# A change to a kernel

A Trainium2 kernel in raw Bass. Each change is traced through the code before it is run; then its result is given, and at the end why.

## The inputs

From the reference program:

~~~python
D_MODEL = 1024
BATCH = 1
SEQ = 256
DEPTH = 2
EPS = 1e-6
CHUNK = 128
RET_HEADS = 4
RET_DK = 256
RET_DV = 512
RET_QK = RET_HEADS * RET_DK
RET_V = RET_HEADS * RET_DV
ROPE_BASE = 10000.0
SSD_INNER = 2 * D_MODEL
SSD_HEADDIM = 64
SSD_HEADS = SSD_INNER // SSD_HEADDIM
SSD_GROUPS = 4
SSD_HPG = SSD_HEADS // SSD_GROUPS
SSD_STATE = 128
SSD_CONV = 4
SSD_BC = SSD_GROUPS * SSD_STATE
SSD_CONV_CH = SSD_INNER + 2 * SSD_BC
D_FF = -(-8 * D_MODEL // (3 * 256)) * 256
IN_SIZES = (RET_QK, RET_QK, RET_V, RET_V, SSD_INNER, SSD_CONV_CH, SSD_HEADS, D_MODEL, D_MODEL)
D_IN = sum(IN_SIZES)
GRID_W = 64
CTX_LEN = 256
N_HEADS = 8
Q_LORA = 256
KV_LORA = 128
QK_NOPE = 64
QK_ROPE = 32
V_HEAD = 64
ATT_WIDTH = N_HEADS * V_HEAD
ATT_SCALE = (QK_NOPE + QK_ROPE) ** -0.5
Q_BLOCK = 128
FOURIER_WIDTH = 256
POOL_WINDOWS = (2, 4, 8, 16)
POOL_GROUP = 64
POOL_WIDTH = POOL_GROUP * len(POOL_WINDOWS)
N_BRANCH = 3
PEER_HEADS = 8
N_KEYS = 128
N_EXPERTS = N_KEYS * N_KEYS
def setup_inputs(seed=0):
    out = dict(first_inputs(seed))
    for name, value in second_inputs(seed + 1).items():
        if name != "x":
            out[name + "_2"] = value
    return out
def setup_inputs(seed=0):
    import zlib
    import numpy as np
    out = dict(_drawn_inputs(seed))
    spreads = {}
    factors = {'d_skip': 4.579,
     'ssd_norm_w': 3.056,
     'ctx_2': 3.904,
     'b_mod_2': 3.782,
     'norm1_g_2': 6.611,
     'norm2_g_2': 35.968,
     'b_gate_2': 8.0,
     'q_norm_g_2': 8.0,
     'kv_norm_g_2': 8.0,
     'pool_scale_2': 8.0,
     'final_g_2': 8.335}
    for name, (base, spread) in spreads.items():
        noise = np.random.default_rng([zlib.crc32(name.encode()), seed]).standard_normal(out[name].shape)
        drawn = base * np.exp(spread * noise) if base else spread * noise
        out[name] = __import__('jax').numpy.asarray(drawn.astype(out[name].dtype))
    for name, factor in factors.items():
        out[name] = (out[name] * factor).astype(out[name].dtype)
    return out
~~~

## The kernel

This version passes the check below. Parts that the changes do not touch are left out, as marked.

~~~python
from contextlib import ExitStack
from itertools import chain
import concourse.bass as bass
from concourse import mybir
import numpy as np
P = 128
EPS = 1e-6
F32 = mybir.dt.float32
U32 = mybir.dt.uint32
ALU = mybir.AluOpType
# ... lines 11 to 17 stand in the diff
GELU_C = 0.7978845608028654
def bc(ap, n):
# ... lines 20 to 26 left out
        self.base, self.start, self.size, self.at = base, start, size, 0
    def get(self, n, shape=None, parts=P):
        assert self.at + n <= self.size, (self.at, n, self.size)
        o = self.start + self.at
        self.at += n
        ap = self.base[0:parts, o:o + n]
        if shape is not None and len(shape) == 2:
            ap = ap.rearrange("p (a b) -> p a b", a=shape[0])
        elif shape is not None and len(shape) == 3:
            ap = ap.rearrange("p (a b c) -> p a b c", a=shape[0], b=shape[1])
        return ap
class Slot:
    def __init__(self, ap, sem=None):
        self.ap, self.sem, self.count, self.freed = ap, sem, 0, None
# ... lines 41 to 43 left out
        self.slot, self.ap, self.before = slot, slot.ap, slot.freed
        slot.freed = "held"
# ... lines 46 to 49 left out
        self.slot.freed = token
class Ring:
    def __init__(self, slots):
        self.slots, self.at = slots, 0
    def take(self):
        s = self.slots[self.at % len(self.slots)]
        self.at += 1
        return Turn(s)
# ... lines 58 to 61 left out
    def __init__(self, bank, full=True):
        self.ap = bank.ap
        self.before = (bank.free_sem, bank.frees) if bank.frees else None
        bank.frees += 1
        self.free = (bank.free_sem, bank.frees)
# ... lines 67 to 71 left out
        self.banks, self.at = banks, 0
    def take(self, full=True):
        b = self.banks[self.at % len(self.banks)]
        self.at += 1
        return Use(b, full)
class Rstd:
    def __init__(self, sm, n, at, mul, add, before, ss, var, done):
        self.sm, self.n, self.at, self.mul, self.add = sm, n, at, mul, add
# ... lines 80 to 86 stand in the diff
        self.nc, self.t, self.out, self.ctx = nc, t, out, ctx
        self.items, self.sems, self.counts = [], {}, {}
        self.mods = nc.dram_tensor("mods", [2, 2, 6, 1024], F32, kind="Internal").ap()
        self.big = ctx.enter_context(nc.sbuf_tensor("big", [P, BIG_N], F32))
        aps = [ctx.enter_context(nc.psum_tensor(f"bank{i}", [P, 512], F32))[:, :] for i in range(8)]
        self.bank = [Bank(a, self.sem(f"full{i}"), self.sem(f"free{i}")) for i, a in enumerate(aps)]
        whole = Arena(self.big, 0, BIG_N)
        self.ident = whole.get(128)
        self.umask = whole.get(128)
        self.ones = whole.get(128)
        self.masks = self.big[:, 128:384]
# ... lines 98 to 103 stand in the diff
        self.VC = whole.get(1024, (2, 512))
        self.small = whole.get(64)
        self.smallb = whole.get(64)
        self.A0 = whole.at
        self.B0 = self.A0 + A_SIZE
        self.col, self.row = {}, {}
# ... lines 110 to 121 left out
    def sem(self, name):
        if name not in self.sems:
            self.sems[name] = self.ctx.enter_context(self.nc.semaphore(name))
        return self.sems[name]
    def tick(self, name, by=1):
        self.counts[name] = self.counts.get(name, 0) + by
        return (self.sem(name), self.counts[name])
    def put(self, kind, **args):
        self.items.append((kind, args))
    def load(self, ring, src, n):
        w = ring.take()
        w.dst, w.src = w.ap[:, 0:n], src
        return w
    def rstd_of(self, sm, at, mul, add):
        key = "a" if sm is self.small else "b"
        r = Rstd(sm, 1, at, mul, add, self.stat_end.get(key), self.tick("squares_done"), self.tick("var_done"),
                 self.tick("rstd_done"))
        self.stat_end[key] = r.var
        return r
    def rstd(self, sm, n, mul, add, apart=False):
        key = "a" if sm is self.small else "b"
        before, rs = self.stat_end.get(key), []
        for at in range(n if apart else 1):
# ... lines 145 to 151 left out
        self.pa, self.py, self.pa2, self.pb = rings
        self.px, self.ps = Banks(self.bank[0:6]), Banks(self.bank[6:8])
        self.put("consts")
        ar = Arena(self.big, self.A0, BIG_N - self.A0)
# ... lines 156 to 196 left out
    def context_stream(self):
        ar = Arena(self.big, self.B0, BIG_N - self.B0)
        few = [Slot(ar.get(2048), self.sem(f"wb{i}")) for i in range(2)]
        mark = ar.at
        yield from self.modulation(self.pb, few, ar)
        ar.at = mark
        self.put("context_in")
        yield "pace", PACES[1]
        yield from self.mix_phase(self.pb, Ring(few), self.smallb, ar, 0, self.C, 1, False)
        yield "pace", PACES[2]
        yield from self.peer_c(self.pb, Ring(few), self.smallb, self.B0 + mark, BIG_N - self.B0 - mark, 9, 0, self.C)
    def context_keys(self):
        ar = Arena(self.big, BIG_N - SIDE, SIDE)
# ... lines 210 to 216 stand in the diff
    def first_block(self):
        put, tick, t = self.put, self.tick, self.t
        sm, X = self.small, self.X
        ar = Arena(self.big, self.A0, A_SIZE)
        hT = ar.get(2048, (8, 256))
        wr = Ring([Slot(ar.get(2048), self.sem(f"wa{i}")) for i in range(3)])
        mem = [ar.get(2048) for _ in range(2)]
        tok1, tok2 = [Ring([Slot(by2(m[:, 1024 * i:1024 * i + 1024])) for i in range(2)]) for m in mem]
        wt = [Slot(m, self.sem(f"wt{i}")) for i, m in enumerate(mem)]
        area = ar.get(6144, (24, 256))
        qk, YT = area[:, 16:24, :], area[:, 0:16, :]
        MT = ar.get(2048, (8, 256))
# ... lines 229 to 237 left out
        early, late = [m.rearrange("p a b -> p (a b)")[:, 0:2048].rearrange("p (t d) -> p t d", t=2) for m in (area, MT)]
        self.x_ok = self.x_ok0 = tick("d_x", 16)
# ... lines 240 to 247 left out
        def turn(tt, hn, r, ready, scale):
            us = [self.pa2.take() for _ in range(2)]
            put("row_turn", src=hn[:, tt, :], dst=hT[:, :, tt * P:(tt + 1) * P], us=us, ready=ready, scale=scale, r=r)
            return us[1].free
        rs = [stats(tt, early) for tt in range(2)]
# ... lines 253 to 255 left out
        for tt in range(2):
            hT_ok = turn(tt, early, None if tt else rs[0], hs[tt], self.col[0, "nmix"])
            yield 1.5
        for l in range(2):
# ... lines 260 to 416 left out
            def merge(first, y_ok, rest, l=l):
                sigs = []
                for i in range(5):
# ... lines 420 to 432 left out
                    for m in range(2):
# ... lines 434 to 440 left out
                        put("branch_out", ws=[w], u=u, YT=YT, ready=y_ok if n == 0 else [], sig=s.ap[:, m, :], s_ok=s_ok,
                            MT=MT[:, n, :], c=c, done=self.mt_ok)
# ... lines 443 to 502 left out
            r0 = stats(0, late)
# ... lines 504 to 507 left out
            if l == 0:
                for s in tok1.slots + tok2.slots:
                    s.freed = us[3].full
                wr = Ring([wa[0], wa[1], wa[2]])
# ... lines 512 to 519 left out
                hT_ok = turn(1, late, r1, h1, self.col[1, "nmix"])
# ... lines 521 to 526 left out
        self.first_r = stats(0, late)
        put("ffn_add", us=us[2:4], X=X[:, 1, :])
        self.x_ok = us[3].free
        self.x_ok = full_rows(1, stats(1, late))
        yield 10
    def modulation(self, banks, few, ar):
        put, tick, t = self.put, self.tick, self.t
        c2, c3 = ar.get(16), ar.get(16)
        bm = Ring([Slot(ar.get(512), self.sem(f"d_bm{i}")) for i in range(2)])
        wr = Ring([Slot(ap, self.sem(f"wm{i}")) for i, ap in enumerate([w.ap for w in few] + [ar.get(2048) for _ in range(5)])])
# ... lines 537 to 547 stand in the diff
                s, b, u = st.take(), self.load(bm, t["bmod"][l, part], 512), banks.take(full=False)
                put("mod_bias", ws=[b])
                for k in range(8):
                    while srcs and len(coming) < 4:
                        coming.append(self.load(wr, srcs.pop(0), 2048))
                        put("mod_weights", w=coming[-1])
                    w = coming.pop(0)
# ... lines 555 to 561 stand in the diff
                put("mod_add", u=u, b=b, s=s, summed=done)
                b.free(u.free)
                turn = (3 * l + part) % 2
# ... lines 565 to 573 stand in the diff
        self.c_ok, self.b_free = u.free, [u.free]
# ... lines 575 to 610 stand in the diff
        parts = [banks.take() for _ in range(2)]
        self.put("low_rank", ws=ws, wt=wt, hT=hT, ready=ready, n=n, u=u, tmp=tmp, dst=dst, gcols=gcols, r=r, parts=parts,
# ... lines 613 to 615 left out
    def keys_values(self, banks, wr, sm, ar, l, hT, hT_ok, K, Vv, cs):
        put, tick, t = self.put, self.tick, self.t
# ... lines 618 to 628 left out
        else:
            r = tick("key_copied")
            put("key_roped", wt=wt, hT=hT, u=u, K=K, rt=rt, cs=cs, u2=banks.take(),
                turned=tick("key_turned"), done=r)
        yield
        w = self.load(wr, t["wukv"][l], 1024)
        ku = [banks.take() for _ in range(4)]
        vu = [banks.take() for _ in range(2)]
        w.free(vu[1].full)
# ... lines 638 to 649 stand in the diff
        attT = ar.get(1024, (4, 256))
        early = rope_on
        wide = rope_on and l == 1
# ... lines 653 to 662 left out
        Q = ar.get(2048, (8, 256), parts=96)
# ... lines 664 to 758 left out
        MT = ar.get(2048, (8, 256))
        m2 = ar.get(1024)
        mixed = None
        for c in range(4):
# ... lines 763 to 774 left out
            put("mix", ws=[w], us=us, srcs=((attT, 0, 4), (fT, 4, 2), (pyT, 6, 2)), sgs=sgs, ty=ty,
                MT=MT[:, 2 * c:2 * c + 2, :], done=mixed, ready=[got["aT"], got["f_ok"], got["py_ok"]] if c == 0 else [])
# ... lines 777 to 790 left out
    def routing(self, ar, b2, wr, sm, l, vec, hT, hT_ok, keys, keys_ok, iot, iot_ok, tvs, gat, eix, qts, GH):
        put, tick, t = self.put, self.tick, self.t
# ... lines 793 to 798 left out
        def rank(tt, h, sc, sc_ok, held=None):
# ... lines 800 to 828 left out
        def score(i):
            u, qt = asked[i]
            v, sc = b2.take(), SC0.take()
# ... lines 832 to 835 left out
        def ranks():
            for tt in range(2):
                for h in range(8):
                    sc, ok = scores[h]
# ... lines 840 to 842 left out
        def route():
# ... lines 844 to 853 left out
    def peer_queries(self, banks, sm, start, size, l, X, vec, ready, indices):
        put, tick, t = self.put, self.tick, self.t
        ar = Arena(self.big, start, size)
        h2 = ar.get(2048, (2, 1024))
# ... lines 858 to 860 left out
        gl = ar.get(128 if vec else 32)
        iot_ok = tick("d_iota_c" if vec else "d_iota_x", 16)
        put("load_iota", dst=iot, done=iot_ok, before=[ready])
# ... lines 864 to 880 stand in the diff
        yield from route()
        yield "pace", PACES[3]
        ar.at = mark
        rr = Ring([Slot(ar.get(1024), self.sem(f"row{i}")) for i in range(gslots)])
# ... lines 885 to 887 left out
        for n, (kind, tt, k) in enumerate(steps):
# ... lines 889 to 913 left out
        self.c_ok, self.b_free = end, [end]
    def peer_x(self, banks, sm, start, size, l, X, side, spare, last):
        put, tick, t = self.put, self.tick, self.t
        wr = Ring(self.wx[:3])
# ... lines 918 to 920 left out
        ar, mark, h2, act, gat, eix, gl, hT, hT_ok, keys, rest = got
# ... lines 922 to 924 left out
        qts = Ring([Slot(both[:, 512 * i:512 * i + 512].rearrange("p (a n) -> p a n", a=2)) for i in range(2)])
        tvs = [ar.get(128, (8, 16)) for _ in range(2)]
# ... lines 927 to 944 stand in the diff
            s = Slot(ap, self.sem(f"pair{len(pairs)}"))
# ... lines 946 to 959 stand in the diff
        ahead, nxt, batch, pending = [], [0], [], []
        def fetch_ahead():
            while nxt[0] < len(steps) and free:
# ... lines 963 to 971 left out
        def rows_up(tt, rows, args):
            ok = tick("act_done")
# ... lines 974 to 992 left out
        for n, (tt, k) in enumerate(steps):
# ... lines 994 to 1031 left out
def tokens_first(pe, u, wt, hT, n=256):
    o = by2(u.ap[:, 0:2 * n])
    for tt in range(2):
# ... lines 1035 to 1041 left out
def turned(u, n):
    return u.ap[:, 0:n * P].rearrange("p (n t) -> p n t", n=n)
def tensor_program(pe, p):
    ident, umask, ones = p.ident, p.umask, p.ones
    def opened(u):
        if u.before:
            pe.wait_ge(*u.before)
    def k8(w):
        return w.dst.rearrange("p (k n) -> p k n", k=8)
    def turn(u, blocks):
        o = turned(u, len(blocks))
        for i, b in enumerate(blocks):
            last = pe.transpose(o[:, i, :], b, ident)
        return last
# ... lines 1056 to 1058 left out
    def keep_busy(u, n):
        for _ in range(n):
            pe.matmul(u.ap[:, 0:256], ident, p.masks, start=True, stop=True)
    def row_turn(src, us, ready, r=None, **_):
# ... lines 1063 to 1091 left out
    def conv_in(ws, hT, conv, ready=None):
# ... lines 1093 to 1099 left out
        for tt, u in enumerate(us):
# ... lines 1101 to 1112 left out
        for h, d, ok, y in ys:
# ... lines 1114 to 1156 left out
        for ok in ready:
# ... lines 1158 to 1169 left out
    def ffn_in(ws, u, hT, ready, **_):
# ... lines 1171 to 1196 left out
    def mod(w, u, cc, k, ready, done):
        if ready:
            pe.wait_ge(*ready)
        if k == 0:
            opened(u)
        pe.wait_ge(*w.full)
# ... lines 1203 to 1222 stand in the diff
            opened(v)
            if tt == 0:
                keep_busy(v, warm)
            pe.wait_ge(*scaled[tt])
            turn(v, [tmp[:, tt, i * P:i * P + P] for i in range(n // P)]).then_inc(v.full[0], 1)
    def key_rope(wt, hT, u, **_):
        opened(u)
        group(pe, u.ap[64:96, 0:256], [(wt[:, k, 128:160], hT[:, k, :]) for k in range(8)]).then_inc(u.full[0], 1)
    def key_roped(wt, hT, u, rt, u2, **_):
# ... lines 1232 to 1235 left out
    def kv_up(ws, ckvT, ku, vu, ready, **_):
# ... lines 1237 to 1246 left out
        for tt, u in enumerate(vu):
            opened(u)
            pe.matmul(u.ap, ckvT[:, 0, tt * P:tt * P + P], w[:, 512:1024], start=True, stop=True).then_inc(u.full[0], 1)
    def q_up(w_ok, wq, cqT, Q, h, u, ready, u2, **_):
# ... lines 1251 to 1264 left out
        for ok in ready:
# ... lines 1266 to 1288 left out
        for tt, v in enumerate(ua):
# ... lines 1290 to 1319 left out
    def mix(ws, us, srcs, ready, **_):
        wk = k8(ws[0])
        for ok in ready:
            pe.wait_ge(*ok)
        pe.wait_ge(*ws[0].full)
        for u, (src, k0, n) in zip(us, srcs):
# ... lines 1326 to 1330 left out
    def token_out(ws, u, MT, ready, **_):
        if ready:
# ... lines 1333 to 1340 stand in the diff
        opened(u)
# ... lines 1342 to 1344 left out
        for tt in range(2):
# ... lines 1346 to 1360 left out
    kinds = dict(consts=consts, row_turn=row_turn, dt=dt, dt_sums=dt_sums, conv_in=conv_in, gate_in=gate_in,
# ... lines 1362 to 1368 stand in the diff
        if kind in kinds:
            kinds[kind](**args)
def vector_program(v, p):
    step_sem = p.sem("vector_step")
    steps = [0]
    def step(inst):
        inst.then_inc(step_sem, 1)
        steps[0] += 1
    def settled():
        if steps[0]:
            v.wait_ge(step_sem, steps[0])
# ... lines 1380 to 1399 left out
    def row_stats(r, **_):
# ... lines 1401 to 1459 left out
        v.scalar_tensor_tensor(conv["dst"], h, 1.0, c, ALU.add, ALU.mult).then_inc(conv["done"][0], 1)
# ... lines 1461 to 1465 left out
        v.scalar_tensor_tensor(gate["dst"], gate["h"].ap, 1.0, by2(u.ap), ALU.add, ALU.mult).then_inc(u.free[0], 1)
# ... lines 1467 to 1495 left out
        for tt in range(2):
# ... lines 1497 to 1529 left out
        for tt, u in enumerate(yp):
# ... lines 1531 to 1545 left out
    def ffn_in(u, c, dst, tanh, **_):
# ... lines 1547 to 1556 left out
    def full_norm(X, by, fw, r, loaded, done):
        v.wait_ge(*loaded)
        v.wait_ge(*r.done)
        v.scalar_tensor_tensor(X, X, by, fw, ALU.mult, ALU.mult).then_inc(done[0], 1)
    def context_in():
        v.wait_ge(p.sem("d_ctx"), 16)
    def mod_c(c2, c3, tanh, done, **_):
# ... lines 1564 to 1567 left out
    def mod_add(u, b, s, summed):
# ... lines 1569 to 1575 left out
            if j == 3:
                i.then_inc(u.free[0], 1)
# ... lines 1578 to 1589 stand in the diff
            v.wait_ge(*u.full)
            v.tensor_tensor(dst[:, :, tt * P:tt * P + P], turned(u, n // P), bc(gcols, P), ALU.mult).then_inc(u.free[0], 1)
    def rotate(ap, o, cs, tmp, n, full, free, done):
        v.wait_ge(*full)
        v.tensor_tensor(tmp, o, bcm(cs[:, 1, :], n), ALU.mult).then_inc(free[0], 1)
# ... lines 1595 to 1598 left out
    def key_roped(u, rt, cs, u2, turned, **_):
# ... lines 1600 to 1606 left out
    def kv_up(vu, Vv, **_):
        for tt, u in enumerate(vu):
            v.wait_ge(*u.full)
            v.tensor_copy(Vv[:, tt, :], u.ap).then_inc(u.free[0], 1)
    def q_up(Q, u2, cs, rt, done, **_):
# ... lines 1612 to 1615 left out
    def load_cs(done, **_):
# ... lines 1617 to 1627 left out
        for tt, u in enumerate(ua):
# ... lines 1629 to 1772 left out
    def peer_add(m5, loaded, acc, X, done, **_):
        v.wait_ge(*loaded)
        v.wait_ge(p.sem("rows_read"), rows_read[0])
        for tt in range(2):
            step(v.tensor_tensor(acc[:, tt, :], acc[:, tt, :], m5, ALU.mult))
        settled()
        for tt in range(2):
# ... lines 1780 to 1783 left out
    def final(X, by, fw, r, loaded, normed, **_):
        v.wait_ge(*loaded)
        v.wait_ge(*r.done)
        v.scalar_tensor_tensor(X, X, by, fw, ALU.mult, ALU.mult).then_inc(normed[0], 1)
    kinds = dict(consts=consts, block_consts=block_consts, row_stats=row_stats, row_turn=row_turn, dt=dt, dt_sums=dt_sums,
# ... lines 1789 to 1795 stand in the diff
                 peer_part=peer_part, peer_add=peer_add, final=final)
    for kind, args in p.items:
        if kind in kinds:
            kinds[kind](**args)
def scalar_program(s, p):
# ... lines 1801 to 1806 left out
        for tt in range(r.n):
# ... lines 1808 to 1811 left out
    def row_stats(src, dump, r, ready):
# ... lines 1813 to 1819 stand in the diff
    def dt(dts, alog, neg, exp, **_):
# ... lines 1821 to 1841 left out
        s.activation(h.ap, by2(u.ap), ACT.Tanh, scale=0.5).then_inc(gate["tanh"][0], 1)
# ... lines 1843 to 1855 left out
        for tt in range(2):
# ... lines 1857 to 1868 left out
    def head_turn(dst, u, **_):
        s.wait_ge(*u.full)
        s.copy(dst, turned(u, 4)).then_inc(u.free[0], 1)
    def branch_gate(u, s=None, **_):
        sc = s
        if sc.before:
            e.wait_ge(*sc.before)
        e.wait_ge(*u.full)
        e.activation(sc.ap, by2(u.ap), ACT.Tanh, scale=0.5).then_inc(u.free[0], 1)
    def ffn_in(u, c, tanh, **_):
# ... lines 1879 to 1881 left out
        s.activation(c.ap[:, 0:256], u.ap[:, 0:256], ACT.Tanh, scale=0.5).then_inc(tanh[0], 1)
    def context_in():
        s.wait_ge(p.sem("d_ctx"), 16)
# ... lines 1885 to 1894 stand in the diff
        squares(r, halves(o), halves(tmp))
        s.wait_ge(*r.done)
        s.wait_ge(*r.ss)
        for tt in range(2):
            s.activation(tmp[:, tt, :], o[:, tt, :], ACT.Copy, scale=r.sm[:, 8 + tt:9 + tt]).then_inc(scaled[tt][0], 1)
    def key_rope(u, K, **_):
        s.wait_ge(*u.full)
        s.copy(K[64:96, :, :], bcm(u.ap[64:96, 0:256], 8)).then_inc(u.free[0], 1)
    def key_roped(K, rt, turned, done, **_):
        s.wait_ge(*turned)
        s.copy(K[64:96, :, :], bcm(rt[64:96, 0, :], 8)).then_inc(done[0], 1)
    def kv_up(K, ku, **_):
        for j, u in enumerate(ku):
            s.wait_ge(*u.full)
            s.copy(K[0:64, 2 * j:2 * j + 2, :], by2(u.ap[0:64, :])).then_inc(u.free[0], 1)
    def q_up(Q, u, **_):
# ... lines 1911 to 1938 left out
    def token_gate(u, bias, s=None, **_):
        sc = s
# ... lines 1941 to 1951 left out
    def peer_scores(u, i, sc, SC1, **_):
# ... lines 1953 to 1956 left out
        s.copy(SC1[:, i, :], u.ap[:, 256:512]).then_inc(u.free[0], 1)
# ... lines 1958 to 1960 left out
    def gelu(u, cubed, tanh, **_):
        s.wait_ge(*cubed)
        s.activation(u, u, ACT.Tanh, scale=GELU_C * 0.044715).then_inc(tanh[0], 1)
    def gelu_all(u, cubed, tanh, **_):
        s.wait_ge(*cubed)
        s.activation(u, u, ACT.Tanh, scale=GELU_C).then_inc(tanh[0], 1)
    def up_pe(d, by, ready, diag, **_):
# ... lines 1968 to 1970 left out
        s.activation(d.ap, p.ident, ACT.Copy, scale=by).then_inc(diag[0], 1)
# ... lines 1972 to 1978 stand in the diff
                 gelu_all=gelu_all, up_pe=up_pe)
    for kind, args in p.items:
        if kind in kinds:
            kinds[kind](**args)
def gpsimd_program(g, p):
# ... lines 1984 to 2000 left out
    kinds = dict(consts=consts, mod_weights=mod_weights, row_stats=root, group_gate=root, score_v=root,
                 low_rank=root, fetch=fetch)
    for kind, args in p.items:
        if kind in kinds:
            kinds[kind](**args)
def sync_program(q, p):
# ... lines 2007 to 2011 left out
    def consts():
        q.dma_start(p.X, t["x"].rearrange("a (t p) d -> p (a t) d", p=P)).then_inc(p.sem("d_x"), 16)
        lane = p.sem("d_consts")
        for dst, src in ((p.ident, t["ident"]), (p.cols.rearrange("p a b -> p (a b)"), t["cols"]),
                         (p.rows.rearrange("p a b -> p (a b)"), t["rows"].to_broadcast([P, 192])),
                         (p.umask, t["umask"]), (p.pmat, t["pmat"])):
            q.dma_start(dst, src).then_inc(lane, 16)
    def load_context():
        q.dma_start(p.C, t["ctx"].rearrange("a (t p) d -> p (a t) d", p=P)).then_inc(p.sem("d_ctx"), 16)
    def block_consts(rmask, rope):
        q.dma_start(rmask.rearrange("p a b -> p (a b)"), t["rmask"]).then_inc(p.sem("d_block"), 16)
# ... lines 2023 to 2029 stand in the diff
    def mods_stored(ready):
        for ok in ready:
            q.wait_ge(*ok)
    def mod_load(gb, sc, sh, srcs, loaded, before):
        for ok in before:
            q.wait_ge(*ok)
        for dst, src in zip((gb, sh, sc), srcs):
            q.dma_start(dst, src).then_inc(loaded[0], 16)
    def load_cs(cs, done, before):
        q.wait_ge(*before[0])
        q.dma_start(cs.rearrange("p a b -> p (a b)"), t["cs"]).then_inc(done[0], 16)
# ... lines 2041 to 2060 left out
    for kind, args in p.items:
# ... lines 2062 to 2086 left out
    cs = np.zeros((96, 2, 256), f)
# ... lines 2088 to 2119 left out
def chunks(w, n=256):
    L, K, N = w.shape
    return w.reshape(L, K // 128, 128, N // n, n).transpose(0, 3, 2, 1, 4).reshape(L, N // n, 128, K // 128 * n)
def columns(v):
    return v.reshape(2, -1, 128).transpose(0, 2, 1)
def layout(i):
# ... lines 2126 to 2129 left out
    parts = [xbc[:, :, 2048:2560], xbc[:, :, 2560:3072]]
# ... lines 2131 to 2147 left out
    t["wd"] = i["w_down"].reshape(2, 11, 2, 128, 1024).transpose(0, 1, 3, 2, 4).reshape(2, 11, 128, 2048)
    perm = cat([np.arange(2048, 3072), np.arange(2048)])
    cw = i["conv_w"][:, :, perm].reshape(2, 4, 24, 128).transpose(0, 3, 2, 1).reshape(2, 128, 96)
# ... lines 2151 to 2157 stand in the diff
    t["x"] = i["x"]
    t["ctx"] = i["ctx_2"]
    t["c2"] = np.stack([i["c_2"].reshape(8, 128), i["c_ctx_2"].reshape(8, 128)], 2).transpose(1, 0, 2).reshape(128, 16)
    bm = np.zeros((2, 3, 4, 32, 512), np.float32)
# ... lines 2162 to 2168 stand in the diff
    t["wcq"] = chunks(w[:, :, 0:256])[:, 0]
    t["wkv"] = chunks(w[:, :, 256:416], 160)[:, 0]
# ... lines 2171 to 2202 left out
~~~

## The check

Each version is built for the chip and then run in the instruction-level simulator with its race detector on. The run must end, and the outputs must be finite and agree with the reference within bounds. A version can fail by a data race, a semaphore race, a deadlock, NaN or inf, wrong values, a read of memory that it has not written, or a refusal by the build. The simulator fills memory that was never written with NaN and refuses most reads of bytes that still belong to an earlier tile.

## Change 1, to the kernel above

~~~diff
--- before.py
+++ after.py
@@ -11,7 +11,7 @@
 ACT = mybir.ActivationFunctionType
 AX = mybir.AxisListType
 COLS = [("nmix", 8), ("nffn", 8), ("snw", 16), ("cw", 96), ("cb", 24),
-        ("qg", 2), ("kvg", 1), ("psc", 2), ("bg", 24)]
+        ("qg", 2), ("kvg", 1), ("psc", 2), ("bg", 24), ("n1", 8), ("n2", 8)]
 NCOL = sum(n for _, n in COLS)
 ROWS = [("dtb", 32), ("alog", 32), ("dsk", 32)]
 ATT_SCALE = 96 ** -0.5
@@ -80,7 +80,7 @@
         self.before, self.ss, self.var, self.done = before, ss, var, done
 PACES = (0.8, 1.8, 1.1, 0.72)
 A_SIZE = 27648
-BIG_N = 53184
+BIG_N = 53208
 SIDE = 8300
 class Plan:
     def __init__(self, nc, t, out, ctx):
@@ -98,6 +98,8 @@
         self.pmat = whole.get(96, parts=96)
         self.cols = whole.get(2 * NCOL, (2, NCOL))
         self.rows = whole.get(192, (2, 96))
+        self.mcols = whole.get(192, (4, 48))
+        self.gcols = whole.get(64, (8, 8))
         self.X = whole.get(2048, (2, 1024))
         self.C = whole.get(2048, (2, 1024))
         self.KC = whole.get(2048, (8, 256), parts=96)
@@ -210,7 +212,7 @@
         hT = ar.get(2048, (8, 256))
         mark = ar.at
         h = ar.get(2048, (2, 1024))
-        hT_ok = yield from self.modulate(self.ps, self.smallb, ar, self.C, 1, 1, 0, "norm1", h, hT, self.c_ok)
+        hT_ok = yield from self.modulate(self.ps, self.smallb, self.C, 1, 1, 0, h, hT)
         ar.at = mark
         self.ctx_kv_ok = yield from self.keys_values(self.ps, Ring(self.wx), self.smallb, ar, 1, hT, hT_ok, self.KC,
                                                      self.VC, None)
@@ -537,11 +539,21 @@
         st = Ring([Slot(ar.get(512)) for _ in range(2)])
         put("load_context")
         tick("d_ctx", 16)
+        put("mod_zero", parts=[s.ap for s in st.slots])
         put("mod_c", c2=c2, c3=c3, loaded=tick("d_c2", 16), tanh=tick("mod_tanh"), done=tick("mod_c_done"))
         cc = c3.rearrange("p (k v) -> p k v", k=8)
         stored = [None, None]
         srcs = [t["wmod"][l, part, k] for l in range(2) for part in range(3) for k in range(8)]
         coming, late = [], []
+        def part_end():
+            l, part, args = late.pop()
+            put("mod_store", **args)
+            u = banks.take()
+            self.cols_ok = u.free
+            c4 = self.mcols[:, 2 * l:2 * l + 2, 16 * part:16 * part + 16].rearrange("p v (j b) -> p v j b", j=4)
+            gains = [(self.gcols[:, 4 * l + 2 * v + part // 2, :], self.mcols[:, 2 * l + v, 8 + 24 * (part // 2):16 + 24 * (part // 2)],
+                      self.col[l, "n2" if part else "n1"]) for v in range(2)] if part != 1 else []
+            put("mod_columns", src=args["rows"], u=u, ready=args["ready"], dst=c4, gains=gains)
         yield 30
         for l in range(2):
             for part in range(3):
@@ -555,7 +567,7 @@
                     done = tick("mod_part", 4)
                     w.free(done)
                     if k == 3 and late:
-                        put("mod_store", **late.pop())
+                        part_end()
                     put("mod", w=w, u=u, cc=cc, k=k, ready=(self.sem("mod_c_done"), 1) if l + part + k == 0 else None,
                         done=done)
                     yield 3
@@ -565,9 +577,9 @@
                 stored[turn] = tick(f"d_st{turn}", 64)
                 s.free(stored[turn])
                 rows = self.mods[l].rearrange("v a d -> v (a d)")
-                late.append(dict(dst=[rows[:, 2048 * part + 512 * j:2048 * part + 512 * j + 512] for j in range(4)],
-                    src=[s.ap[32 * j:32 * j + 2, :] for j in range(4)], ready=u.free, done=stored[turn]))
-        put("mod_store", **late.pop())
+                late.append((l, part, dict(rows=s.ap, dst=[rows[:, 2048 * part + 512 * j:2048 * part + 512 * j + 512] for j in range(4)],
+                    src=[s.ap[32 * j:32 * j + 2, :] for j in range(4)], ready=u.free, done=stored[turn])))
+        part_end()
         for w in few:
             w.freed = done
         self.mods_ok = list(stored)
@@ -575,36 +587,54 @@
         put("mods_stored", ready=self.mods_ok)
     def mix_phase(self, banks, wr, sm, ar, l, X, vec, rope_on):
         hT = ar.get(2048, (8, 256))
+        cs = None
+        if rope_on:
+            cs = ar.get(512, (2, 256), parts=96)
+            cs_ok = self.tick("d_cs", 16)
+            self.put("load_cs", cs=cs, done=cs_ok, before=[self.x_ok])
         mark = ar.at
         h = ar.get(2048, (2, 1024))
-        hT_ok = yield from self.modulate(banks, sm, ar, X, l, vec, 0, "norm1", h, hT, self.c_ok if vec else self.x_ok)
+        hT_ok = yield from self.modulate(banks, sm, X, l, vec, 0, h, hT)
         ar.at = mark
-        yield from self.mixer(banks, wr, sm, ar, l, hT, hT_ok, X, vec, rope_on)
+        yield from self.mixer(banks, wr, sm, ar, l, hT, hT_ok, X, vec, rope_on, cs)
     c_ok = first_r = None
-    def modulate(self, banks, sm, ar, X, l, vec, which, gname, h, hT, ready):
+    def modulate(self, banks, sm, X, l, vec, which, h, hT):
+        put, tick = self.put, self.tick
+        r0, self.first_r = (None, self.first_r) if vec else (self.first_r, None)
+        rs = [r0 or self.rstd_of(sm, 0, 1.0 / 1024, EPS), self.rstd_of(sm, 1, 1.0 / 1024, EPS)]
+        ready = self.c_ok if vec else self.x_ok
+        for tt in range(1 if r0 else 0, 2):
+            put("row_stats", src=X[:, tt, :], dump=h[:, tt, :], r=rs[tt], ready=ready)
+        yield 3
+        done = [tick("rows_scaled"), tick("rows_scaled_v")]
+        put("row_scale", src=X[:, 0, :], dst=h[:, 0, :], by=sm[:, 8:9], r=rs[0], done=done[0], ready=ready)
+        put("row_scale_v", src=X[:, 1, :], dst=h[:, 1, :], by=sm[:, 9:10], r=rs[1], done=done[1])
+        yield 3
+        gain, shift = self.gcols[:, 4 * l + 2 * vec + which // 3, :], self.mcols[:, 2 * l + vec, 8 * which:8 * which + 8]
+        for tt in range(2):
+            us = [banks.take() for _ in range(2)]
+            put("col_turn", h=h[:, tt, :], us=us, dst=hT[:, :, tt * P:(tt + 1) * P], done=done[tt], gain=gain, shift=shift,
+                cols_ok=self.cols_ok, r=None if vec or tt else rs[0])
+            yield 3
+        return [u.free for u in us]
+    def modulated_rows(self, l, vec, which, gname, h, memory, ready):
         put, tick, t = self.put, self.tick, self.t
-        gb, sc, sh = ar.get(1024), ar.get(1024), ar.get(1024)
+        gb, sc, sh = memory
         srcs = [t[gname][l].to_broadcast([P, 1024]), self.mods[l, vec, which:which + 1, :].to_broadcast([P, 1024]),
                 self.mods[l, vec, which + 1:which + 2, :].to_broadcast([P, 1024])]
         lane = "d_mod_c" if vec else "d_mod_x"
         tick(lane, 32)
-        r0, self.first_r = (None, self.first_r) if vec else (self.first_r, None)
-        rs = [r0 or self.rstd_of(sm, 0, 1.0 / 1024, EPS), self.rstd_of(sm, 1, 1.0 / 1024, EPS)]
-        put("mod_load", gb=gb, sc=sc, sh=sh, srcs=srcs, loaded=tick(lane, 16), before=self.b_free if vec else [self.x_ok])
-        for tt in range(1 if r0 else 0, 2):
-            put("row_stats", src=X[:, tt, :], dump=h[:, tt, :], r=rs[tt], ready=ready)
-        put("mod_gain", gb=gb, sc=sc, loaded=(self.sem(lane), self.counts[lane]))
-        yield 7
-        done = [tick("mod_rows") for _ in range(2)]
-        for tt in range(2):
-            put("mod_row", X=X[:, tt, :], h=h[:, tt, :], by=sm[:, 8 + tt:9 + tt], gain=sc, sh=sh, r=rs[tt], done=done[tt])
-        yield 7
-        for tt in range(2):
-            us = [banks.take() for _ in range(2)]
-            put("mod_turn", h=h[:, tt, :], us=us, dst=hT[:, :, tt * P:(tt + 1) * P], done=done[tt],
-                r=None if vec or tt else rs[0])
-            yield 2
-        return us[1].free
+        put("mod_load", gb=gb, sc=sc, sh=sh, srcs=srcs, loaded=tick(lane, 16), before=ready)
+        full = (self.sem(lane), self.counts[lane])
+        def rows(turned):
+            put("mod_gain", gb=gb, sc=sc, loaded=full)
+            yield 1.3
+            for tt in range(2):
+                done = tick("mod_rows")
+                put("mod_row", h=h[:, tt, :], gain=sc, sh=sh, ready=turned, done=done)
+                yield 2.5
+            return done
+        return rows
     def low_rank(self, banks, sm, ws, wt, hT, ready, n, tmp, dst, gcols):
         u = banks.take()
         r = self.rstd(sm, 2, 1.0 / n, EPS)
@@ -638,12 +668,9 @@
         put("kv_up", ws=[w], ckvT=ckvT, K=K, Vv=Vv, ku=ku, vu=vu, ready=low.free)
         yield
         return [r, ku[3].free, vu[1].free]
-    def mixer(self, banks, wr, sm, ar, l, hT, hT_ok, X, vec, rope_on):
+    def mixer(self, banks, wr, sm, ar, l, hT, hT_ok, X, vec, rope_on, cs):
         put, tick, t = self.put, self.tick, self.t
-        cs = None
         if rope_on:
-            cs = ar.get(512, (2, 256), parts=96)
-            put("load_cs", cs=cs, done=tick("d_cs", 16), before=[hT_ok])
             K, Vv = ar.get(2048, (8, 256), parts=96), ar.get(1024, (2, 512))
         else:
             K, Vv = self.KC, self.VC
@@ -864,17 +891,20 @@
         mark = ar.at
         hT = ar.get(2048, (8, 256))
         keys = ar.get(2048, (16, 128))
-        m3 = ar.at
-        hT_ok = yield from self.modulate(banks, sm, ar, X, l, vec, 3, "norm2", h2, hT, ready)
-        ar.at = m3
         keys_ok = tick("d_keys_c" if vec else "d_keys_x", 16)
         put("load_keys", dst=keys, src=t["keys"][l], done=keys_ok, before=[ready])
+        hT_ok = yield from self.modulate(banks, sm, X, l, vec, 3, h2, hT)
         return ar, mark, h2, act, gat, eix, gl, hT, hT_ok, keys, dict(keys=keys, keys_ok=keys_ok, iot=iot, iot_ok=iot_ok)
     def peer_c(self, banks, wr, sm, start, size, gslots, l, X):
         put, tick, t = self.put, self.tick, self.t
         got = yield from self.peer_queries(banks, sm, start, size, l, X, 1, self.c_ok, 2)
         ar, mark, h2, act, gat, eix, gl, hT, hT_ok, keys, rest = got
+        m3 = ar.at
+        rows = self.modulated_rows(l, 1, 3, "norm2", h2, [ar.get(1024) for _ in range(3)], self.b_free)
+        rows_ok = yield from rows(hT_ok)
+        ar.at = m3
         qts = Ring([Slot(ar.get(512, (2, 256)))])
+        qts.slots[0].freed = rows_ok
         tvs = [ar.get(128, (8, 16)) for _ in range(2)]
         route, _, _, _, ix_ok, gates_ok, _ = self.routing(ar, banks, wr, sm, l, 1, hT, hT_ok, tvs=tvs, gat=gat, eix=eix, qts=qts,
                                                        GH=8, **rest)
@@ -927,18 +957,25 @@
         parts = self.routing(ar, Banks(banks.banks[4:6]), wr, sm, l, 0, hT, hT_ok, tvs=tvs, gat=gat, eix=[eix], qts=qts, GH=1, **rest)
         _, query, score, ranks, ix_ok, gates_ok, ended = parts
         yield "alone"
+        dgs = Ring([Slot(ar.get(128)) for _ in range(5)])
+        places = [ar.get(2048) for _ in range((ar.size - ar.at) // 2048)]
+        rows = self.modulated_rows(l, 0, 3, "norm2", h2, [places[-2][:, 0:1024], places[-2][:, 1024:2048], places[-1][:, 0:1024]],
+                                   [self.x_ok])
         route = ranks()
         for i in range(9):
             if i < 8:
                 query(i, early[i] if i < 3 else None)
             if i:
                 score(i - 1)
+            if i == 1:
+                for _ in range(4):
+                    next(route)
+                rows_ok = yield from rows(hT_ok)
         m5, m5_ok = both, tick("d_m5_x", 16)
         put("load_row", dst=m5, src=self.mods[l, 0, 5:6, :].to_broadcast([P, 1024]), done=m5_ok, before=[ended["keys"]])
         if last:
             fw, fw_ok, dump = last.get(1024), tick("d_final", 16), last.get(1024)
             put("load_row", dst=fw, src=t["fnorm"][1].to_broadcast([P, 1024]), done=fw_ok, before=[ended["keys"]])
-        dgs = Ring([Slot(ar.get(128)) for _ in range(5)])
         by_pe = [[Use(banks.banks[2 * tt + i]) for i in range(2)] for tt in range(2)]
         pairs, free = [], []
         def more(ap, freed=None):
@@ -946,14 +983,16 @@
             s.count, s.freed = self.pair_counts.get(len(pairs), 0), freed
             pairs.append(s)
             free.append(s)
-        while ar.size - ar.at >= 2048:
-            more(ar.get(2048))
+        for ap in places[:-2]:
+            more(ap)
         for ap in spare:
             more(ap)
         lent = []
         for w in (self.wx[3], self.wx[4], self.wx[2]):
             more(w.ap, w.freed)
             lent.append((w, pairs[-1]))
+        for ap in places[-2:]:
+            more(ap, rows_ok)
         more(hT.rearrange("p a b -> p (a b)"), ended["hT"])
         more(keys.rearrange("p a b -> p (a b)"), ended["keys"])
         steps = [(tt, k) for tt in range(2) for k in range(128)]
@@ -1203,20 +1242,24 @@
         for j in range(4):
             pe.matmul(u.ap[32 * j:32 * j + 2, :], cc[:, k, :], w.dst[:, 512 * j:512 * j + 512], start=(k == 0),
                              stop=(k == 7), tile_position=(0, 32 * j)).then_inc(done[0], 1)
-    def mod_turn(h, us, done, r=None, **_):
+    def mod_columns(src, u, ready, **_):
+        opened(u)
+        pe.wait_ge(*ready)
+        turn(u, [src[:, b * P:b * P + P] for b in range(4)]).then_inc(u.full[0], 1)
+    def col_turn(h, us, done, r=None, **_):
         for g, u in enumerate(us):
             opened(u)
             if g == 0:
                 if r:
-                    keep_busy(u, 12)
+                    keep_busy(u, 8)
                     pe.wait_ge(*r.done)
-                    keep_busy(u, 7)
+                    keep_busy(u, 2)
                 pe.wait_ge(*done)
             turn(u, [h[:, (4 * g + i) * P:(4 * g + i + 1) * P] for i in range(4)]).then_inc(u.full[0], 1)
     def low_rank(ws, wt, hT, ready, n, u, tmp, parts, scaled, warm, **_):
         opened(u)
-        if ready:
-            pe.wait_ge(*ready)
+        for ok in ready or ():
+            pe.wait_ge(*ok)
         pe.wait_ge(*ws[0].full)
         tokens_first(pe, u, wt, hT, n=n).then_inc(u.full[0], 1)
         for tt, v in enumerate(parts):
@@ -1333,8 +1376,8 @@
             pe.wait_ge(*ready)
         token_chunk(u, ws[0], MT)
     def peer_q(w, u, hT, ready, **_):
-        if ready:
-            pe.wait_ge(*ready)
+        for ok in ready or ():
+            pe.wait_ge(*ok)
         channel_chunk(u, w, hT)
     def peer_scores(u, qt, keys, i, ready, keys_ok, **_):
         o = by2(u.ap)
@@ -1362,7 +1405,7 @@
                  xs_turn=xs_turn, group_mask=group_mask, heads=heads, heads_end=heads_end, group_turn=group_turn,
                  v_in=v_in, rope_in=rope_in, scores=scores, score_v=score_v, head_turn=group_turn,
                  branch_gate=branch_gate, branch_out=branch_out, mix_out=mix_out, ffn_in=ffn_in, ffn_out=ffn_out, ffn_last=ffn_last, mod=mod,
-                 mod_turn=mod_turn, low_rank=low_rank, key_rope=key_rope, key_roped=key_roped, kv_up=kv_up, q_up=q_up,
+                 mod_columns=mod_columns, col_turn=col_turn, low_rank=low_rank, key_rope=key_rope, key_roped=key_roped, kv_up=kv_up, q_up=q_up,
                  att_score=att_score, att_turnp=att_turnp, att_out=att_out, att_turn=att_turn, fourier=fourier, pool=pool,
                  token_gate=token_gate, mix=mix, token_out=token_out, peer_q=peer_q, peer_scores=peer_scores, up_pe=up_pe)
     for kind, args in p.items:
@@ -1578,12 +1621,43 @@
     def mod_gain(gb, sc, loaded):
         v.wait_ge(*loaded)
         step(v.scalar_tensor_tensor(sc, sc, 1.0, gb, ALU.add, ALU.mult))
-    def mod_row(X, h, by, gain, sh, r, done, **_):
+    def mod_row(h, gain, sh, ready, done):
+        for ok in ready:
+            v.wait_ge(*ok)
+        settled()
+        step(v.tensor_tensor(h, h, gain, ALU.mult))
+        settled()
+        v.tensor_tensor(h, h, sh, ALU.add).then_inc(done[0], 1)
+        v.wait_ge(*done)
+    def mod_zero(parts):
+        for a in parts:
+            step(v.memset(a, 0.0))
+        settled()
+    def mod_columns(u, dst, gains, **_):
+        v.wait_ge(*u.full)
+        src = turned(u, 4).rearrange("p b (j r) -> p r j b", j=4)[:, 0:2]
+        if gains:
+            step(v.tensor_copy(dst, src))
+            settled()
+            for i, (gain, scale, norm) in enumerate(gains):
+                o = v.scalar_tensor_tensor(gain, scale, 1.0, norm, ALU.add, ALU.mult)
+                if i:
+                    o.then_inc(u.free[0], 1)
+                else:
+                    step(o)
+        else:
+            v.tensor_copy(dst, src).then_inc(u.free[0], 1)
+        v.wait_ge(*u.free)
+    def row_scale_v(src, dst, by, r, done):
         v.wait_ge(*r.done)
-        settled()
-        step(v.scalar_tensor_tensor(h, X, by, gain, ALU.mult, ALU.mult))
-        settled()
-        v.tensor_tensor(h, h, sh, ALU.add).then_inc(done[0], 1)
+        v.tensor_scalar(dst, src, by, None, ALU.mult).then_inc(done[0], 1)
+    def col_turn(us, dst, gain, shift, cols_ok, **_):
+        u = us[1]
+        v.wait_ge(*cols_ok)
+        v.wait_ge(*u.full)
+        for k in range(4, 8):
+            i = v.tensor_scalar(dst[:, k, :], turned(u, 4)[:, k - 4, :], gain[:, k:k + 1], shift[:, k:k + 1], ALU.mult, ALU.add)
+        i.then_inc(u.free[0], 1)
     def low_rank(n, dst, gcols, r, parts, **_):
         spread(r)
         for tt, u in enumerate(parts):
@@ -1789,7 +1863,8 @@
                  conv_in=conv_in, gate_in=gate_in, group_mask=group_mask, heads=heads, group_gate=group_gate,
                  group_turn=group_turn, rope_in=rope_in, scores=scores, score_v=score_v, head_gate=head_gate,
                  branch_out=branch_out, mix_out=mix_out, ffn_in=ffn_in, ffn_add=ffn_add, full_norm=full_norm, mod_c=mod_c,
-                 context_in=context_in, mod_add=mod_add, mod_gain=mod_gain, mod_row=mod_row, low_rank=low_rank, key_roped=key_roped, kv_up=kv_up,
+                 context_in=context_in, mod_add=mod_add, mod_gain=mod_gain, mod_row=mod_row, mod_zero=mod_zero,
+                 mod_columns=mod_columns, row_scale_v=row_scale_v, col_turn=col_turn, low_rank=low_rank, key_roped=key_roped, kv_up=kv_up,
                  q_up=q_up, load_cs=load_cs, att_score=att_score, fourier=fourier, pool=pool, mix=mix, token_out=token_out,
                  rank_keys=rank_keys, rank_pairs=rank_pairs, rank_index=rank_index, gates=gates, gates_end=gates_end,
                  gelu=gelu, gelu_end=gelu_end, gelu_all=gelu_all, gelu_all_end=gelu_all_end, down=down, up=up,
@@ -1813,7 +1888,9 @@
         if ready:
             s.wait_ge(*ready)
         squares(r, [src], [dump])
-    def row_scale(src, dst, by, r, done):
+    def row_scale(src, dst, by, r, done, ready=None):
+        if ready:
+            s.wait_ge(*ready)
         s.wait_ge(*r.done)
         s.wait_ge(*r.ss)
         s.activation(dst, src, ACT.Copy, scale=by).then_inc(done[0], 1)
@@ -1885,10 +1962,13 @@
     def mod_c(c2, c3, loaded, tanh, **_):
         s.wait_ge(*loaded)
         s.activation(c3, c2, ACT.Tanh, scale=0.5).then_inc(tanh[0], 1)
-    def mod_turn(us, dst, **_):
-        for g, u in enumerate(us):
-            s.wait_ge(*u.full)
-            s.copy(dst[:, 4 * g:4 * g + 4, :], turned(u, 4)).then_inc(u.free[0], 1)
+    def col_turn(us, dst, gain, shift, cols_ok, **_):
+        u = us[0]
+        s.wait_ge(*cols_ok)
+        s.wait_ge(*u.full)
+        for k in range(4):
+            i = s.activation(dst[:, k, :], turned(u, 4)[:, k, :], ACT.Identity, bias=shift[:, k:k + 1], scale=gain[:, k:k + 1])
+        i.then_inc(u.free[0], 1)
     def low_rank(n, u, tmp, r, scaled, **_):
         o = by2(u.ap[:, 0:2 * n])
         s.wait_ge(*u.full)
@@ -1972,7 +2052,7 @@
     e = s
     kinds = dict(consts=consts, row_stats=row_stats, row_scale=row_scale, dt=dt, conv_in=conv_in, gate_in=gate_in,
                  xs_turn=xs_turn, heads=heads, group_gate=group_gate, v_in=v_in, score_v=score_v, head_turn=head_turn,
-                 branch_gate=branch_gate, ffn_in=ffn_in, mod_c=mod_c, context_in=context_in, mod_turn=mod_turn,
+                 branch_gate=branch_gate, ffn_in=ffn_in, mod_c=mod_c, context_in=context_in, col_turn=col_turn,
                  low_rank=low_rank, key_rope=key_rope, key_roped=key_roped, kv_up=kv_up, q_up=q_up,
                  att_out=att_out, att_turn=att_turn, att_turnp=att_turnp, att_score=att_score, fourier=fourier, pool=pool,
                  token_gate=token_gate, peer_q=peer_q, peer_scores=peer_scores, gates=gates, gelu=gelu,
@@ -2023,7 +2103,7 @@
         q.dma_start(rope.rearrange("p a b -> p (a b)"), t["rope"]).then_inc(p.sem("d_block"), 16)
     def mod_c(c2, loaded, **_):
         q.dma_start(c2, t["c2"]).then_inc(loaded[0], 16)
-    def mod_store(dst, src, ready, done):
+    def mod_store(dst, src, ready, done, **_):
         q.wait_ge(*ready)
         for to, part in zip(dst, src):
             q.dma_start(to, part).then_inc(done[0], 16)
@@ -2151,7 +2231,7 @@
     cb = columns(i["conv_b"][:, perm])
     cols = {"nmix": columns(i["norm_mix_w"]), "nffn": columns(i["norm_ffn_w"]), "snw": columns(i["ssd_norm_w"]),
             "cw": cw, "cb": cb, "qg": columns(i["q_norm_g_2"]), "kvg": columns(i["kv_norm_g_2"]),
-            "psc": columns(i["pool_scale_2"]), "bg": columns(i["b_gate_2"])}
+            "psc": columns(i["pool_scale_2"]), "bg": columns(i["b_gate_2"]), "n1": columns(i["norm1_g_2"]), "n2": columns(i["norm2_g_2"])}
     c = cat([cols[n] for n, _ in COLS], 2)
     t["cols"] = c.transpose(1, 0, 2).reshape(128, 2 * NCOL)
     t["rows"] = cat([i["dt_bias"], i["a_log"], i["d_skip"]], 1).reshape(1, 192)
@@ -2162,7 +2242,6 @@
     bm[:, :, :, 0:2] = i["b_mod_2"].reshape(2, 3, 4, 1, 512)
     t["bmod"] = bm.reshape(2, 3, 128, 512)
     t["wmod"] = i["w_mod_2"].reshape(2, 8, 128, 3, 2048).transpose(0, 3, 1, 2, 4)
-    t["norm1"] = i["norm1_g_2"].reshape(2, 1, 1024)
     t["norm2"] = i["norm2_g_2"].reshape(2, 1, 1024)
     t["fnorm"] = np.stack([i["final_norm_w"], i["final_g_2"]], 0).reshape(2, 1, 1024)
     w = i["w_in_2"]
~~~

### Trace

1. Hunks in order.
 - COLS gains "n1" and "n2"; NCOL goes 181 → 197. BIG_N goes 53184 → 53208.
 - New persistent tiles `mcols` [128,4,48] and `gcols` [128,8,8].
 - `modulation` gains `mod_zero` and `part_end`, which takes an extra PSUM bank per part and emits `mod_columns`.
 - `mix_phase` allocates and loads `cs` before `h`, behind `x_ok`.
 - `modulate` scales rows, transposes, and applies gain and shift per partition in `col_turn`. `modulated_rows` builds the row form afterwards for the expert phases.
 - `peer_c` and `peer_x` place the row buffers anew. PE readiness becomes a list in `low_rank` and `peer_q`.
 - Tables, sync `mod_store` and the host layout follow; `t["norm1"]` is gone.

2. Does the space fit? The tile is 53208·4 = 212832 bytes per partition. The Trainium skill's SBUF page leaves about 208 KiB after the descriptor scratch, so next to nothing remains. No other SBUF tensor is printed.
 - Fixed part before: 384+96+362+192+6144+1024+128 = 8330. After: +32+192+64 = 8618.
 - The B area is 53208−8618−27648 = 16942, formerly 17206.
 - `modulation` needs 4096 + 32 + 1024 + 10240 + 1024 = 16416, which leaves 526.
 - `peer_c` has 12846 after `few`. Its gather stage needs h2 2048 + 9·1024 = 11264 plus small tiles, leaving 1582 words for tiles in left-out lines. That total cannot be formed.
 - `context_keys` loses 3072 words of demand inside its 8300.

3. Are all bytes read by the new transposes written? PE reads `src[:, b*P:b*P+P]` over 128 partitions, while the sums concern rows 32j and 32j+1. `mod_zero` memsets both 512-word slots and settles, before any `mod_add` in the vector queue. No NaN enters through rows 2..31.

4. Is the index map right? For part 0, u[p,b,32j+r] holds row r, channel 512j+128b+p, hence column 4j+b. The view `"p b (j r) -> p r j b"` sliced 0:2 gives strides 1, 32, 128, matching `(j b)`. Part 2 fills columns 32..47.
 - Old code zipped `(gb, sh, sc)` with norm, mods[which], mods[which+1], so shift is `which` and scale is `which+1`.
 - New shift is `8*which` (0 or 24). New scale is `8+24*(part//2)` (8 or 32).
 - The gain index is 4l+2v+part//2 on the write and 4l+2vec+which//3 on the read, at most 7. They agree.

5. Can the extra bank hang? At k == 3 of part 1, PE meets `mod_columns` while part 1's group is open. With a ring of two: part 0 on bank 0, part 1 on bank 1, columns 0 on bank 0, part 2 on bank 1, columns 1 on bank 0. `opened(u)` for columns 0 waits for part 0's `mod_add`, already in the vector queue. Only a ring of one would close a circle. The size of `pb` is left out; its printed uses do not establish it.

6. Is the `st` slot reused too soon? `s.free(stored[turn])` covers only the store. The PE read of part p is covered because vector `mod_columns` waits `u.full`, and it sits ahead of `mod_add` of part p+2 in that queue. The ready value is the `mod_add` free, incremented at j == 3 after all four writes.

7. Are `gcols` and `mcols` visible? `tensor_copy` then `settled()` precedes the gain reads, as the Trainium skill's VectorE page demands for a same-engine read after write. The gain with i = 1 increments `u.free`, followed by `v.wait_ge(*u.free)`. Both readers wait `cols_ok`, whose final value comes from the last part. Earlier parts are held by that same vector wait.

8. `modulate`: the dump and the scaled row share h. Row 0: `row_scale` waits `r.done` and `r.ss`. Row 1: vector waits `r.done`, which follows the squares and therefore the dump and `ready`. The PE waits `done[tt]`. Then scalar reads only us[0] and vector only us[1]: different banks, so no collision. Each use increments its free semaphore once, on the last of four operations. The returned list covers both halves of tt = 1, and in-order engines cover tt = 0. `low_rank` and `peer_q` iterate that list; other consumers in left-out lines are not judged.

9. Operands: Identity ACTIVATE takes [P,1] bias and scale. `tensor_scalar` reads one PSUM tensor and two fp32 pointers and writes SBUF. Both are legal. The new zero is a plain fp32 memset.

10. `cs` now lands at offset 2048..2560 from the phase's start, and `h` starts at 2560. If the phase starts where the first block's arena did, `cs` overlies weight slot 0. The load waits `x_ok`, which follows the last ffn matmuls through `stats(1, late)`. The old `h` dump and `mod_load` were gated by that same event on this area. K then covers the `h` bytes, but its writers follow PE work behind `hT_ok`, so the transposes are done.

11. Removing `mod_gain` drops the wait that placed later engine writes behind the mods stores. The last `st` slot lies near the end of B, words 15392..16416. Sync still executes `mods_stored`, and the mixer's later matmuls need weights. Which queue loads `ws` is left out; `mod_bias` with `ws=[b]` and no gpsimd kind for it points to sync.

12. `peer_c`: gb, sc, sh occupy m3..m3+3072, and qts, tvs and scores reuse it. The slot gets `freed = rows_ok`, so the query copy waits. Score copies follow that copy. Vector tiles follow `v.wait_ge(*done)`. `mod_row` waits `hT_ok`, so PE has read h2 before it is rewritten, and `settled()` stands between gain, product and sum. Lane totals: 32 + 16 = 48 for three loads.

13. `peer_x`: rows sit in places[-2] and places[-1], loaded behind `[self.x_ok]`. Those slots join `pairs` only with `rows_ok`, so gathers cannot overtake. Could context work placed by `yield "alone"` still use those bytes after `x_ok`? That depends on `start` and `size`, which are left out; inside the A area `x_ok` suffices. Four `next(route)` calls come after `score(0)` only; how many yields one rank has is also left out.

14. Weighing. Index maps, zero fill and semaphores close on printed lines; bank use does too but for the size of `pb`. The riskiest new access is the row load into places[-2:] under `x_ok` alone; its release is closed by `more(ap, rows_ok)`, its start rests on unseen bounds. Next come the arena totals. No fault follows from the printed lines, so the forecast is a pass with some doubt for a race there.

Verdict before the run: it passes the check (chance of passing: 69 in 100).

### Result

The version passed the check. It also gave the right result on a Trainium2 chip.

## Why change 1 passed

A near version failed with a data race:

~~~text
RaceCondition: Single-core race (core 0)
WRITE(big) without proper synchronization with prior op READ(big) which is DVE instruction #539, but this WRITE is only synchronized with DVE instructions through #538.
Prior Instruction I-11299 : DVE TensorScalarPtr wait:S[d_mod_c]>=48 out=[dt.float32@big_set+48698:[[53208, 128], [1, 1024]]] in=[dt.float32@big_set+48698:[[53208, 128], [1, 1024]], 1, dt.float32@big_set+47674:[[53208, 128], [1, 1024]]] op0=AluOpType.add reverse0=False op1=AluOpType.mult reverse1=False apply_transpose=False is_tensor_scalar_addr=False is_scalar_tensor_tensor=True is_tensor_tensor_scan=False negate_second_output=False  update:S[vector_step]++1
[cut]
~~~

From that version to this one:

~~~diff
--- before.py
+++ after.py
@@ -905,4 +905,5 @@
         ar.at = m3
         qts = Ring([Slot(ar.get(512, (2, 256)))])
+        qts.slots[0].freed = rows_ok
         tvs = [ar.get(128, (8, 16)) for _ in range(2)]
         route, _, _, _, ix_ok, gates_ok, _ = self.routing(ar, banks, wr, sm, l, 1, hT, hT_ok, tvs=tvs, gat=gat, eix=eix, qts=qts,
~~~

The riskiest point is the reuse of memory in `peer_c`. The three row buffers start at `m3`; then `ar.at = m3` makes `qts` start there too. The message fixes the places: the instruction waits `S[d_mod_c]>=48`, writes `big_set+48698` and also reads `big_set+47674`. That is `mod_gain`, with `sc` at 48698 and `gb` at 47674. The 512-word `qts` slot is 47674 to 48185, inside `gb`.

Without the added line the slot recorded no earlier owner to wait for. The query's chain of waits reached DVE only through #538, while #539 still read `gb`. The racing writer is cut; it is likely the ScalarE `peer_q` copy into the slot.

`qts.slots[0].freed = rows_ok` hands the turn the last `mod_rows` value. That value is incremented by the second `mod_row`'s add, which comes after `mod_gain` in the vector stream, and each `mod_row` runs `settled()` first. So whoever takes the slot is ordered behind all uses of the rows.

The rule comes from the code and the message: arena reuse orders nothing by itself. The next owner on another engine needs a semaphore value that covers the old owner's last access. In the kernel before the change, `modulate` consumed these buffers before the transposes, so `hT_ok` already covered them.

The trace in hindsight. Step 12 decided it: it names the reuse from m3 and closes it with `freed = rows_ok`. Its 48 agrees with the message.

Step 11 is false in "The last `st` slot lies near the end of B, words 15392..16416". That range is both slots; the last is 15904..16416. The bound 16416 stands.

Step 14 ranks the `peer_x` row load as riskiest; the near failure was at the place closed in step 12.

Steps 2, 5, 8, 10, 11 and 13 leaned on left-out lines: small tiles, ring size, list consumers, arena starts, the loading queue, the yields of one rank. The pass settles the space and hang doubts, and shows no race there in the simulator; the chip run gave right values.

To carry over. When a change moves a computation later and then rewinds an arena pointer over its scratch buffers, check that the first slot allocated there starts with a release value that covers the last engine's access to them, since a wait that guarded the old order may now fire before that access.
